# A change to a kernel

A Trainium2 kernel in Tile. Each change is traced through the code before it is run; then its result is given, and at the end why.

## The inputs

From the reference program:

~~~python
D_MODEL = 1024
BATCH = 1
SEQ = 128
DEPTH = 1
DEC_BATCH = 1
DEC_SEQ = 512
PAST_LEN = 128
GRID_W = 64
N_MIXERS = 2
BRANCH_WIDTH = D_MODEL
N_FOURIER_GROUPS = 4
HEAD_DIM = 64
N_HEADS = BRANCH_WIDTH // HEAD_DIM
N_KV_HEADS = 4
GQA_GROUP = N_HEADS // N_KV_HEADS
KV_WIDTH = N_KV_HEADS * HEAD_DIM
WINDOW = 128
BLOCK = 128
ROPE_THETA = 10000.0
EPS = 1e-6
NEG_INF = -1e30
kernel_name = "hybrid_fnet_swa_dit_step"
_drawn_inputs = setup_inputs
def setup_inputs(seed: int = 0) -> dict:
    key = jax.random.key(seed)
    ks = jax.random.split(key, 24)
    f32 = jnp.float32
    D, E = D_MODEL, BRANCH_WIDTH
    nrm = lambda k, shape, s: jax.random.normal(k, shape, f32) * s
    return {
        "x_prompt": nrm(ks[0], (BATCH, SEQ, D), 1.0),
        "x_sample": nrm(ks[1], (DEC_BATCH, DEC_SEQ, D), 1.0),
        "cache_k_l1": nrm(ks[2], (DEC_BATCH, PAST_LEN, N_KV_HEADS, HEAD_DIM), 1.0),
        "cache_v_l1": nrm(ks[3], (DEC_BATCH, PAST_LEN, N_KV_HEADS, HEAD_DIM), 1.0),
        "c": nrm(ks[4], (DEC_BATCH, D), 1.0),
        "c_ctx": nrm(ks[5], (D,), 1.0),
        "norm_w_l0": 1.0 + nrm(ks[6], (D,), 0.02),
        "w_mod_l0": nrm(ks[7], (D, 3 * D), 0.5 * D ** -0.5),
        "b_mod_l0": nrm(ks[8], (3 * D,), 0.02),
        "w_in_l0": nrm(ks[9], (D, 2 * E), D ** -0.5),
        "w_out_l0": nrm(ks[10], (E, D), E ** -0.5),
        "norm_w_l1": 1.0 + nrm(ks[11], (D,), 0.02),
        "w_mod_l1": nrm(ks[12], (D, 3 * D), 0.5 * D ** -0.5),
        "b_mod_l1": nrm(ks[13], (3 * D,), 0.02),
        "w_in_l1": nrm(ks[14], (D, 2 * E + 2 * KV_WIDTH), D ** -0.5),
        "q_norm_w_l1": 1.0 + nrm(ks[15], (HEAD_DIM,), 0.02),
        "k_norm_w_l1": 1.0 + nrm(ks[16], (HEAD_DIM,), 0.02),
        "sink_l1": nrm(ks[17], (N_HEADS,), 0.5),
        "w_out_l1": nrm(ks[18], (E, D), E ** -0.5),
    }
def setup_inputs(seed=0):
    import zlib
    import numpy as np
    out = dict(_drawn_inputs(seed))
    spreads = {}
    factors = {'norm_w_l0': 8.0, 'b_mod_l0': 4.866}
    for name, (base, spread) in spreads.items():
        noise = np.random.default_rng([zlib.crc32(name.encode()), seed]).standard_normal(out[name].shape)
        drawn = base * np.exp(spread * noise) if base else spread * noise
        out[name] = __import__('jax').numpy.asarray(drawn.astype(out[name].dtype))
    for name, factor in factors.items():
        out[name] = (out[name] * factor).astype(out[name].dtype)
    return out
~~~

## The kernel

This version passes the check below.

~~~python
from contextlib import ExitStack
import numpy as np
import concourse.bass as bass
import concourse.tile as tile
from concourse import mybir
from concourse._compat import with_exitstack
F32 = mybir.dt.float32
F32R = mybir.dt.float32r
F16 = mybir.dt.float16
AF = mybir.ActivationFunctionType
ALU = mybir.AluOpType
PSUM = bass.MemoryType.PSUM
P = 128
D = 1024
SL = 512
SC = 128
T = SL + SC
X_SHIFT, X_CTX, X_LAT, X_SIN = 0, 2, 67, 324
X_END = 642
X_COLS = 644
KT = D // P
G = 4
EPS = 1e-6
X_BITS = 8
T_BITS = 23
DESCALE = 2.0 ** -(X_BITS + T_BITS)
BINS = np.concatenate([4 * np.arange(64), 4 * np.arange(64) + 2, 2 * np.arange(128) + 1])
ORDER_L = np.concatenate([BINS, [256], 512 - BINS[1:]])
ORDER_C = np.concatenate([np.arange(64), [64], 128 - np.arange(1, 64)])
ORDER_K = np.concatenate([np.arange(128), [128], 256 - np.arange(1, 128)])
ORDER_E = np.concatenate([256 * g + ORDER_K for g in range(G)])
C_EE, C_EO, C_O0, C_O1, C_CT = 0, 128, 256, 512, 768
C_SEQ = 898
C_COS, C_SIN, C_ALT, C_ODD = 0, 128, 256, 384
C_CH = 896
C_SEL, C_KV, C_MISC = 0, 2, 4
def seq_tables():
    def cs(bins, rows, n):
        ang = 2 * np.pi * ((rows[:, None] * bins[None, :]) % n) / n
        return np.cos(ang), np.sin(ang)
    s = np.arange(128)
    out = np.zeros((P, C_SEQ))
    c, q = cs(4 * np.arange(64), s, 512)
    q[:, 0] = np.where(s % 2 == 0, 1.0, -1.0)
    out[:, C_EE : C_EE + 128] = np.concatenate([c, q], 1)
    c, q = cs(4 * np.arange(64) + 2, s, 512)
    out[:, C_EO : C_EO + 128] = np.concatenate([c, q], 1)
    for base, at in ((0, C_O0), (128, C_O1)):
        c, q = cs(2 * np.arange(128) + 1, s + base, 512)
        out[:, at : at + 256] = np.concatenate([c, q], 1)
    out *= 2.0**T_BITS / np.sqrt(512 * 256.0)
    c, q = cs(np.arange(64), ORDER_C, 128)
    q[:, 0] = np.where(ORDER_C % 2 == 0, 1.0, -1.0)
    out[:, C_CT : C_CT + 128] = np.concatenate([c, q], 1) * (2.0**T_BITS / np.sqrt(128 * 256.0))
    return out
def channel_tables():
    out = np.zeros((P, C_CH))
    k = np.arange(128)
    ang = 2 * np.pi * ((k[:, None] * k[None, :]) % 256) / 256
    out[:, C_COS : C_COS + 128] = np.cos(ang)
    out[:, C_SIN : C_SIN + 128] = -np.sin(ang)
    out[:, C_ALT] = np.where(k % 2 == 0, 1.0, -1.0)
    for g in range(G):
        for row in (g, 4 + g, 32 + g, 36 + g):
            out[row, C_ODD + 128 * g : C_ODD + 128 * g + 128] = np.where(k % 2 == 0, 0.0, -2.0)
    return out.astype(np.float32)
def misc_tables():
    out = np.zeros((P, C_MISC))
    for j in range(4):
        out[32 * j, C_SEL] = 1.0
        out[32 * j + 1, C_SEL + 1] = 1.0
    out[:, C_KV] = 128 / np.sqrt(128 * 256.0)
    out[:, C_KV + 1] = 512 / np.sqrt(512 * 256.0)
    return out.astype(np.float32)
@with_exitstack
def fourier_step(ctx: ExitStack, tc: tile.TileContext, a):
    nc = tc.nc
    ctx.enter_context(tc.manual_schedule(engines={mybir.EngineType.PE, mybir.EngineType.SP}))
    const = ctx.enter_context(tc.tile_pool(name="const", bufs=1))
    xpool = ctx.enter_context(tc.tile_pool(name="xpool", bufs=KT))
    wpool = ctx.enter_context(tc.tile_pool(name="wpool", bufs=7))
    mpool = ctx.enter_context(tc.tile_pool(name="mpool", bufs=4))
    tmp = ctx.enter_context(tc.tile_pool(name="tmp", bufs=2))
    acc_ps = ctx.enter_context(tc.tile_pool(name="acc_ps", bufs=1, space=PSUM))
    side_ps = ctx.enter_context(tc.tile_pool(name="side_ps", bufs=3, space=PSUM))
    p1_cm = tc.tile_pool(name="p1", bufs=1)
    p1 = p1_cm.__enter__()
    def bank(name):
        return side_ps.tile([P, 512], F32, tag="side", name=name)
    small = const.tile([P, 6 * KT + C_MISC + 4 * KT], F32, name="small")
    misc = small[:, 6 * KT : 6 * KT + C_MISC]
    w_mid = small[:, 6 * KT + C_MISC :].rearrange("p (k g) -> p k g", g=G)
    ident = const.tile([P, P], F32, name="ident")
    sel = misc[:, C_SEL : C_SEL + 2]
    H = D // 2
    xn = [p1.tile([P, D], F32, name=f"xn{i}") for i in range(5)]
    for i in (0, 2, 1):
        nc.sync.dma_start(xn[i], a["x_nat"][i])
    for h in range(2):
        nc.sync.dma_start(xn[3][:, H * h : H * h + H], a["x_nat"][3][:, H * h : H * h + H])
    nc.sync.dma_start(small, a["small"])
    wm = {}
    def load_mod(k):
        for q in range(2):
            wm[k, q] = mpool.tile([P, 4, 256], F32, name=f"wm{k}_{q}", tag="wm")
            nc.sync.dma_start(wm[k, q], a["w_mod"][k, :, 4 * q : 4 * q + 4, :])
    load_mod(0)
    nc.sync.dma_start(xn[4], a["x_nat"][4])
    seq_h = const.tile([P, C_SEQ], F16, name="seq_h")
    seq_l = const.tile([P, C_SEQ], F16, name="seq_l")
    for t, src in ((seq_h, a["seq_h"]), (seq_l, a["seq_l"])):
        nc.sync.dma_start(t, src)
    raw, wsplit = {}, {}
    def load_piece(n):
        if n < 48:
            c, k = divmod(n, KT)
            src = a["w_in"][c, k] if c < 4 else a["w_out"][c - 4, k]
            raw[n] = wpool.tile([P, 512], F32, name=f"ws{n}", tag="ws", bufs=5)
            nc.sync.dma_start(raw[n], src)
    def fold_piece(n):
        if n < 16:
            t = raw[n]
            raw[n] = wpool.tile([P, 512], F32, name=f"wf{n}", tag="wf", bufs=2)
            nc.vector.tensor_tensor(raw[n][:, 0:256], t[:, 0:256], t[:, 256:512], op=ALU.add)
            nc.vector.tensor_tensor(raw[n][:, 256:512], t[:, 0:256], t[:, 256:512], op=ALU.subtract)
    def high_piece(n):
        if n < 48:
            hi = wpool.tile([P, 512], F32R, name=f"wh{n}", tag="wh")
            nc.scalar.copy(hi, raw[n])
            wsplit[n] = (hi, None)
    def low_piece(n):
        if n < 48:
            t, hi = raw.pop(n), wsplit[n][0]
            lo = wpool.tile([P, 512], F32R, name=f"wl{n}", tag="wl")
            nc.vector.tensor_tensor(lo, t, hi, op=ALU.subtract)
            wsplit[n] = (hi, lo)
    def split_piece(n):
        fold_piece(n)
        high_piece(n)
        low_piece(n)
    load_piece(0)
    nc.sync.dma_start(ident, a["ident"])
    load_mod(1)
    load_piece(1)
    mhalf = const.tile([P, 2], F32, name="mhalf")
    warm = const.tile([P, 1], F32, name="warm")
    cs = const.tile([P, KT, 32], F32, name="cs")
    b_zero = const.tile([P, 2, X_SIN], F32, name="b_zero")
    mid = const.tile([40, X_SIN], F32R, name="mid")
    w_mid_s = const.tile([P, KT, 2 * G], F32R, name="w_mid_s")
    nc.gpsimd.memset(mhalf, -0.5)
    nc.scalar.activation(warm, mhalf[:, 0:1], AF.Silu)
    nc.gpsimd.memset(cs, 0.0)
    nc.gpsimd.memset(b_zero, 0.0)
    nc.gpsimd.tensor_copy(mid, b_zero[0:40, 0, :])
    nw = small[:, 2 * KT : 3 * KT]
    b_shift = small[:, 3 * KT : 4 * KT]
    b_scale = const.tile([P, KT], F32, name="b_scale")
    nw2 = const.tile([P, KT], F32, name="nw2")
    kv = misc[:, C_KV : C_KV + 2]
    def condition():
        for j in range(2):
            nc.scalar.activation(cs[:, :, j], small[:, j * KT : (j + 1) * KT], AF.Silu)
        nc.gpsimd.tensor_scalar(b_scale, small[:, 4 * KT : 5 * KT], 1.0, None, ALU.add)
        nc.gpsimd.tensor_scalar(nw2, nw, DESCALE, None, ALU.mult)
        nc.gpsimd.tensor_copy(w_mid_s[:, :, 0:G], w_mid)
        nc.gpsimd.tensor_tensor(w_mid_s[:, :, G : 2 * G], w_mid, w_mid_s[:, :, 0:G], op=ALU.subtract)
    ss = const.tile([P, 6], F32, name="ss")
    r256 = const.tile([P, 5], F32, name="r256")
    c1, c0 = 2.0 ** (-2 * X_BITS) / D, EPS * 2.0 ** (-2 * X_BITS)
    junk = p1.tile([P, D], mybir.dt.bfloat16, name="junk")
    def square(i, c0, c1, at):
        nc.scalar.activation(
            junk[:, c0:c1], xn[i][:, c0:c1], AF.Square, accum_out=ss[:, at : at + 1]
        )
    def square_dve(i, at):
        t = p1.tile([P, D], F32, name="squares")
        nc.vector.scalar_tensor_tensor(
            t, xn[i], 1.0, xn[i], ALU.mult, ALU.mult, accum_out=ss[:, at : at + 1]
        )
    v = const.tile([P, 5], F32, name="v")
    def mean(i, at, plus=c0):
        nc.gpsimd.tensor_scalar(v[:, i : i + 1], ss[:, at : at + 1], c1, plus, ALU.mult, ALU.add)
    def rms(i, j):
        cols = slice(i, j, 2)
        nc.gpsimd.tensor_tensor(r256[:, cols], v[:, cols], mhalf[:, 0 : (j - i + 1) // 2], op=ALU.pow)
    fold = {
        n: [p1.tile([P, D], F16, name=f"{n}_{q}") for q in "hl"] for n in ("aa", "ab", "b0", "b1", "c")
    }
    part = {n: p1.tile([P, H], F32, name=n) for n in ("y0", "y1", "b0", "b1", "s0", "s1", "aa", "ab")}
    def at_half(c0, c1):
        return slice(c0 % H, c0 % H + c1 - c0)
    def fold_scale(i, c0, c1, dve=False):
        y, x, r = part[f"y{i}"][:, at_half(c0, c1)], xn[i + 2][:, c0:c1], r256[:, i + 2 : i + 3]
        if dve:
            nc.vector.tensor_scalar(y, x, r, None, ALU.mult)
        else:
            nc.scalar.activation(y, x, AF.Identity, scale=r)
    def fold_pair(i, c0, c1):
        y, b, s = (part[n][:, at_half(c0, c1)] for n in (f"y{i}", f"b{i}", f"s{i}"))
        x, r = xn[i][:, c0:c1], r256[:, i : i + 1]
        nc.vector.scalar_tensor_tensor(s, x, r, y, ALU.mult, ALU.add)
        nc.vector.scalar_tensor_tensor(b, x, r, y, ALU.mult, ALU.subtract)
    def fold_sum(c0, c1):
        to = at_half(c0, c1)
        s0, s1, aa, ab = (part[n][:, to] for n in ("s0", "s1", "aa", "ab"))
        nc.vector.tensor_tensor(aa, s0, s1, op=ALU.add)
        nc.vector.tensor_tensor(ab, s0, s1, op=ALU.subtract)
    NAMES = ("b0", "b1", "aa", "ab")
    def fold_high(c0, c1, names=NAMES):
        for n in names:
            nc.scalar.copy(fold[n][0][:, c0:c1], part[n][:, at_half(c0, c1)])
    def fold_low(c0, c1, names=NAMES):
        for n in names:
            hi, lo = (x[:, c0:c1] for x in fold[n])
            nc.vector.tensor_tensor(lo, part[n][:, at_half(c0, c1)], hi, op=ALU.subtract)
    def fold_ctx(c0, c1):
        hi, lo = (x[:, c0:c1] for x in fold["c"])
        r = r256[:, 4:5]
        nc.scalar.activation(hi, xn[4][:, c0:c1], AF.Identity, scale=r)
        nc.vector.scalar_tensor_tensor(lo, xn[4][:, c0:c1], r, hi, ALU.mult, ALU.subtract)
    sh = const.tile([P, KT, 2], F32, name="sh")
    a2 = const.tile([P, KT, 2], F32, name="a2")
    a8 = const.tile([P, KT, 2], F32, name="a8")
    sh2 = const.tile([P, KT, 2], F32, name="sh2")
    mods = {}
    idle = const.tile([P, 512], F16, name="idle")
    def warm_up(out, n):
        for _ in range(n):
            nc.tensor.matmul(out, idle[:, 0:P], idle, start=True, stop=True)
    def modulate(k):
        pm = bank(f"pm{k}")
        if k == 0:
            warm_up(pm, 9)
        for ko in range(KT):
            j = ko % 4
            if k == 0 and ko == 4:
                warm_up(bank("warm"), 4)
            nc.tensor.matmul(
                pm[32 * j : 32 * j + 32, 0:256], cs[:, ko, :], wm[k, ko // 4][:, j, :],
                start=ko < 4, stop=ko >= 4,
            )
        t = tmp.tile([P, 256], F32, name="part")
        nc.scalar.copy(t, pm[:, 0:256])
        mods[k] = (pm, t)
    def scale_shift(k):
        pm, t = mods.pop(k)
        m = pm[:, 256:260]
        for j in range(2):
            nc.tensor.matmul(
                m[:, 2 * j : 2 * j + 2], t[:, 128 * j : 128 * j + 128], sel, start=True, stop=True
            )
        nc.vector.tensor_scalar(
            a2[:, k, :], m[:, 0:2], b_scale[:, k : k + 1], nw2[:, k : k + 1], ALU.add, ALU.mult
        )
        nc.vector.tensor_scalar(sh[:, k, :], m[:, 2:4], b_shift[:, k : k + 1], None, ALU.add)
        xh = xpool.tile([P, X_COLS], F32R, name=f"xh{k}", tag="ah")
        xl = xpool.tile([P, X_COLS], F32R, name=f"xl{k}", tag="al")
        xs[k] = (xh, xl)
        nc.gpsimd.tensor_tensor(sh2[:, k, :], sh[:, k, :], kv, op=ALU.mult)
        nc.gpsimd.tensor_copy(xh[:, 0:2], sh2[:, k, :])
        nc.gpsimd.tensor_tensor(xl[:, 0:2], sh2[:, k, :], xh[:, 0:2], op=ALU.subtract)
    xs, seqs = {}, {}
    ctx_ps = {}
    def seq_products(k, out, terms):
        kk = slice(P * k, P * k + P)
        jobs = []
        for name, at, width in terms:
            hi, lo = fold[name]
            jobs += [(hi, seq_h, at, width), (lo, seq_h, at, width)]
        jobs += [(fold[name][0], seq_l, at, width) for name, at, width in terms]
        for n, (x_, t_, at, width) in enumerate(jobs):
            nc.tensor.matmul(
                out, x_[:, kk], t_[:, at : at + width], start=n == 0, stop=n == len(jobs) - 1
            )
    def sequence(k):
        pl = bank(f"pl{k}")
        view = pl.rearrange("p (q n) -> p q n", q=2)
        seq_products(k, view[:, :, 128:256], [("b0", C_O0, 256), ("b1", C_O1, 256)])
        seq_products(k, view[:, :, 0:64], [("aa", C_EE, 128)])
        seq_products(k, view[:, :, 64:128], [("ab", C_EO, 128)])
        pc = bank(f"pc{k}")
        seq_products(k, pc[:, 0:130], [("c", C_CT, 130)])
        seqs[k] = (pl, pc)
    def pair(x):
        first = x[:, X_CTX : X_CTX + 65]
        return bass.AP(
            first.tensor, first.offset, [first.ap[0], [X_COLS - X_CTX - 65, 2], first.ap[1]]
        )
    def evacuate(k):
        pl, pc = seqs.pop(k)
        cv = pc[:, 0:130].rearrange("p (q n) -> p q n", q=2)
        sl, sc = a2[:, k, 1:2], a2[:, k, 0:1]
        lat = [x[:, X_LAT : X_LAT + SL] for x in xs[k]]
        ctx = [pair(x) for x in xs[k]]
        nc.scalar.activation(lat[0], pl, AF.Identity, scale=sl)
        nc.scalar.activation(ctx[0], cv, AF.Identity, scale=sc)
        nc.vector.scalar_tensor_tensor(lat[1], pl, sl, lat[0], ALU.mult, ALU.subtract)
        nc.vector.scalar_tensor_tensor(ctx[1], cv, sc, ctx[0], ALU.mult, ALU.subtract)
    accs = {}
    def chunk(c):
        if c not in accs:
            accs[c] = [acc_ps.tile([P, 512], F32, name=f"acc{c}_{f}", tag=f"acc{f}") for f in range(5)]
            if c == 5:
                accs[c].append(bank("acc5_5"))
        return accs[c]
    def three(n, act):
        (wh, wl), (xh, xl) = wsplit[n], act
        return ((wh, xh), (wl, xh), (wh, xl))
    def product_u(n, f):
        c, k = divmod(n, KT)
        cols = slice(0, X_SIN) if f < 2 else slice(X_SIN, X_END)
        acc = chunk(c)[f][:, 0 : cols.stop - cols.start]
        for i, (w_, x_) in enumerate(three(n, xs[k])):
            nc.tensor.matmul(
                acc, w_[:, P * f : P * f + P], x_[:, cols],
                start=k == 0 and i == 0, stop=k == KT - 1 and i == 2,
            )
    def product_mid(k):
        acc = chunk(0)[4][0 : 2 * G, 0:X_SIN]
        for i, x_ in enumerate(xs[k]):
            nc.tensor.matmul(
                acc, w_mid_s[:, k, :], x_[:, 0:X_SIN],
                start=k == 0 and i == 0, stop=k == KT - 1 and i == 1,
            )
    def product(n, f, act, cols=slice(0, SL)):
        c, k = divmod(n, KT)
        acc = chunk(c)[f][:, cols] if cols.start == 0 else chunk(c)[5][:, cols]
        for i, (w_, x_) in enumerate(three(n, act)):
            nc.tensor.matmul(
                acc, w_[:, P * f : P * f + P], x_[:, cols],
                start=k == 0 and i == 0, stop=k == KT - 1 and i == 2,
            )
    def product_ctx(n, act):
        c, k = divmod(n, KT)
        acc = chunk(c)[4]
        for i, (w_, x_) in enumerate(three(n, act)):
            nc.tensor.matmul(
                acc, x_[:, SL:T], w_, start=k == 0 and i == 0, stop=k == KT - 1 and i == 2
            )
    ch_h = const.tile([P, C_CH], F32R, name="ch_h")
    ch_l = const.tile([P, 2 * P], F32R, name="ch_l")
    chs = {}
    def load_channel_tables():
        chs["raw"] = p1.tile([P, C_CH], F32, name="ch")
        nc.sync.dma_start(chs["raw"], a["ch"])
    def split_channel_tables():
        t = chs.pop("raw")
        nc.scalar.copy(ch_h, t)
        nc.vector.tensor_tensor(ch_l, t[:, 0 : 2 * P], ch_h[:, 0 : 2 * P], op=ALU.subtract)
    late = {}
    def open_late():
        p1_cm.__exit__(None, None, None)
        p2 = ctx.enter_context(tc.tile_pool(name="p2", bufs=KT))
        late["xt"] = late["u"] = p2
        late["yl"] = [p2.tile([P, SL], F32, name=f"yl{e}", tag="y") for e in range(KT)]
        late["yc"] = p2.tile([P, KT, SC], F32, name="yc", bufs=1)
    us = {}
    def shift_u(acc):
        dc = acc[:, X_CTX : X_LAT + 1 : X_LAT - X_CTX]
        t = tmp.tile([P, 2], F32, name="dc")[0 : acc.shape[0]]
        nc.vector.tensor_copy(t, acc[:, 0:2])
        nc.vector.tensor_tensor(dc, dc, t, op=ALU.add)
    def split_u(c, f):
        g = 2 * c + f % 2
        if f < 2:
            shift_u(accs[c][f])
            us[g] = [late["u"].tile([P, X_END], F32R, name=f"u{q}{g}", tag="u") for q in "hl"]
        cols = slice(X_CTX, X_SIN) if f < 2 else slice(X_SIN, X_END)
        src = accs[c][f][:, X_CTX:X_SIN] if f < 2 else accs[c][f][:, 0 : X_END - X_SIN]
        hi, lo = (x[:, cols] for x in us[g])
        nc.scalar.copy(hi, src)
        nc.vector.tensor_tensor(lo, src, hi, op=ALU.subtract)
    def split_mid():
        acc = accs[0][4][0 : 2 * G, :]
        shift_u(acc)
        src = acc[:, X_CTX:X_SIN]
        hi, lo = (mid[p : p + 2 * G, X_CTX:X_SIN] for p in (0, 32))
        nc.scalar.copy(hi, src)
        nc.vector.tensor_tensor(lo, src, hi, op=ALU.subtract)
    def transform(out, at, uh, ul, last=True):
        tb = slice(at, at + P)
        nc.tensor.matmul(out, ch_h[:, tb], uh, start=True, stop=False)
        nc.tensor.matmul(out, ch_h[:, tb], ul, start=False, stop=False)
        nc.tensor.matmul(out, ch_l[:, tb], uh, start=False, stop=last)
    def middle(out, g):
        tb = slice(C_ODD + P * g, C_ODD + P * g + P)
        nc.tensor.matmul(out, ch_h[0:40, tb], mid[:, X_CTX:X_SIN], start=False, stop=True)
    def alternate(out, uh, ul):
        tb = slice(C_ALT, C_ALT + P)
        nc.tensor.matmul(out, ch_h[:, tb], uh, start=True, stop=False)
        nc.tensor.matmul(out, ch_h[:, tb], ul, start=False, stop=True)
    def channel(g):
        pa, pb, pe = bank(f"pa{g}"), bank(f"pb{g}"), bank(f"pe{g}")
        uh, ul = us.pop(g)
        cos, sin = slice(X_CTX, X_SIN), slice(X_SIN, X_END)
        w = X_SIN - X_CTX
        transform(pb[:, 0 : X_END - X_SIN], C_SIN, uh[:, sin], ul[:, sin])
        transform(pa[:, 0:w], C_COS, uh[:, cos], ul[:, cos], False)
        middle(pa[:, 0:w], g)
        alternate(pe[:, 0:w], uh[:, cos], ul[:, cos])
        bs = b_zero[:, g % 2, :]
        nc.scalar.copy(bs[:, 66:321], pb[:, 0:255])
        nc.scalar.copy(bs[:, 1:64], pb[:, 255:318])
        y1, y2 = late["yl"][2 * g], late["yl"][2 * g + 1]
        c1, c2 = late["yc"][:, 2 * g, :], late["yc"][:, 2 * g + 1, :]
        nc.vector.tensor_tensor(y1[:, 0:257], pa[:, 65:w], bs[:, 65:w], op=ALU.add)
        nc.vector.tensor_tensor(y2[:, 0:257], pa[:, 65:w], bs[:, 65:w], op=ALU.subtract)
        nc.vector.tensor_tensor(c1[:, 0:65], pa[:, 0:65], bs[:, 0:65], op=ALU.add)
        nc.vector.tensor_tensor(c2[:, 0:65], pa[:, 0:65], bs[:, 0:65], op=ALU.subtract)
        nc.scalar.copy(y1[:, 257:512], y2[:, 1:256])
        nc.scalar.copy(y2[:, 257:512], y1[:, 1:256])
        nc.scalar.copy(y2[0:1, 0:257], pe[0:1, 65:w])
        nc.scalar.copy(y2[0:1, 257:512], pe[0:1, 66:321])
        nc.scalar.copy(c2[0:1, 0:65], pe[0:1, 0:65])
    def mirror_context():
        y1, y2 = late["yc"][:, 0::2, :], late["yc"][:, 1::2, :]
        nc.vector.tensor_copy(y2[:, :, 65:128], y1[:, :, 1:64])
        nc.vector.tensor_copy(y1[:, :, 65:128], y2[:, :, 1:64])
        nc.vector.tensor_copy(y1[0:1, :, 65:128], y1[0:1, :, 1:64])
        nc.vector.tensor_copy(y2[0:1, :, 65:128], y2[0:1, :, 1:64])
    turned = {}
    def turn_copy(c):
        turned[c] = tmp.tile([P, 512], F32, name=f"turn{c}", tag="turn")
        nc.scalar.copy(turned[c], accs[c][4])
    def turn(c):
        pt, t = bank(f"turned{c}"), turned.pop(c)
        for e in range(4):
            nc.tensor.transpose(pt[:, 128 * e : 128 * e + 128], t[:, 128 * e : 128 * e + 128], ident)
        return pt
    rb = const.tile([P, T], F32, name="rb")
    xt, hs = {}, {}
    def spread_rms(i):
        pr = bank(f"pr{i}")
        for j in range(4 * i, min(4 * i + 4, 5)):
            nc.tensor.matmul(
                pr[:, P * (j % 4) : P * (j % 4) + P],
                r256[:, j : j + 1].to_broadcast([P, P]), ident, start=True, stop=True,
            )
        if i == 1:
            nc.scalar.copy(rb[:, SL:T], pr[:, 0:P])
        chs["pr"] = pr
    def spread_rms_copy():
            rt = tmp.tile([P, T], F32, name="rt", tag="t", bufs=4)
            nc.scalar.copy(rt[:, 0:SL], chs.pop("pr"))
            for at, src in (
                (0, rt[:, 0:256:4]), (64, rt[:, 2:256:4]), (128, rt[:, 1:256:2]),
                (256, rt[:, 256:257]), (257, rt[:, 508:256:-4]), (320, rt[:, 510:256:-4]),
                (384, rt[:, 511:256:-2]),
            ):
                nc.gpsimd.tensor_copy(rb[:, at : at + src.shape[-1]], src)
    def load_tokens(k):
        xt[k] = late["xt"].tile([P, T], F32, name=f"xt{k}", tag="xt")
        nc.sync.dma_start(xt[k], a["x_t"][k])
    def plain(k):
        hh = xpool.tile([P, X_COLS], F32R, name=f"hh{k}", tag="ah")
        hl = xpool.tile([P, X_COLS], F32R, name=f"hl{k}", tag="al")
        t1 = tmp.tile([P, T], F32, name="t1", tag="t", bufs=4)
        for j, cols in ((1, slice(0, SL)), (0, slice(SL, T))):
            s, b = a8[:, k, j : j + 1], sh[:, k, j : j + 1]
            nc.vector.scalar_tensor_tensor(
                t1[:, cols], xt[k][:, cols], s, rb[:, cols], ALU.mult, ALU.mult
            )
            nc.scalar.activation(hh[:, cols], t1[:, cols], AF.Identity, bias=b)
            nc.vector.scalar_tensor_tensor(
                hl[:, cols], t1[:, cols], b, hh[:, cols], ALU.add, ALU.subtract
            )
        hs[k] = (hh, hl)
    ys, zs = {}, {}
    def silu_z(c):
        for f in range(4):
            zs[f] = tmp.tile([P, SL], F32, name=f"z{f}", tag="t", bufs=4)
            nc.scalar.activation(zs[f], accs[c][f], AF.Silu)
    def mix(c, f):
        y = late["yl"][4 * (c - 2) + f]
        nc.vector.tensor_tensor(y, y, zs[f], op=ALU.mult)
    def mix_ctx(c):
        pt = turn(c)
        zc = tmp.tile([P, 4, SC], F32, name="zc", tag="turn")
        nc.scalar.activation(zc.rearrange("p e n -> p (e n)"), pt, AF.Silu)
        y = late["yc"][:, 4 * (c - 2) : 4 * (c - 2) + 4, :]
        nc.vector.tensor_tensor(y, y, zc, op=ALU.mult)
    def split_y(e):
        yh = xpool.tile([P, X_COLS], F32R, name=f"yh{e}", tag="ah")
        yl = xpool.tile([P, X_COLS], F32R, name=f"yl{e}", tag="al")
        for src, cols in ((late["yl"][e], slice(0, SL)), (late["yc"][:, e, :], slice(SL, T))):
            nc.scalar.copy(yh[:, cols], src)
            nc.vector.tensor_tensor(yl[:, cols], src, yh[:, cols], op=ALU.subtract)
        ys[e] = (yh, yl)
    gate = const.tile([P, KT], F32, name="gate")
    ones = const.tile([P, P], F32, name="ones")
    ones_r = const.tile([P, P], F32R, name="ones_r")
    nc.gpsimd.memset(ones, 1.0)
    nc.gpsimd.tensor_copy(ones_r, ones)
    gacc, xc, wg = {}, {}, {}
    def load_gate(ko):
        wg[ko] = mpool.tile([P, D], F32, name=f"wg{ko}", tag="wm")
        nc.sync.dma_start(wg[ko], a["w_gate"][ko])
    def gate_products(ko):
        w = wg.pop(ko)
        if ko == 0:
            for n in range(2):
                for j in range(2):
                    gacc[j, n] = late["u"].tile([P, X_END], F32, name=f"gacc{j}{n}", tag="u")[:, 0:512]
                    nc.gpsimd.memset(gacc[j, n], 0.0)
                    nc.sync.dma_start(gacc[j, n][0:1, :], a["b_gate"][:, 512 * n : 512 * n + 512])
                xc[n] = late["u"].tile([P, X_END], F32, name=f"xc{n}", tag="u")[:, 0:512]
                nc.sync.dma_start(xc[n], a["x_nat"][4][:, 512 * n : 512 * n + 512])
        for n in range(2):
            for j in range(2):
                t = gacc[j, n]
                nc.vector.scalar_tensor_tensor(
                    t, w[:, 512 * n : 512 * n + 512], cs[:, ko, j : j + 1], t, ALU.mult, ALU.add
                )
    gb = {}
    def split_gates():
        for n in range(2):
            hi = tmp.tile([P, 512], F32R, name=f"gh{n}", tag="g")
            lo = tmp.tile([P, 512], F32R, name=f"gl{n}", tag="g")
            nc.scalar.copy(hi, gacc[0, n])
            nc.vector.tensor_tensor(lo, gacc[0, n], hi, op=ALU.subtract)
            gb[n] = (hi, lo)
    def gates():
        pg = bank("pg")
        for d in range(KT):
            nc.tensor.matmul(
                pg[:, d : d + 1], gacc[1, d // 4][:, P * (d % 4) : P * (d % 4) + P], ones[:, 0:1],
                start=True, stop=True,
            )
        nc.vector.tensor_copy(gate, pg[:, 0:KT])
        for n in range(2):
            pb = bank(f"pgb{n}")
            hi, lo = gb[n]
            nc.tensor.matmul(pb, ones_r, hi, start=True, stop=False)
            nc.tensor.matmul(pb, ones_r, lo, start=False, stop=True)
            gb[n] = late["u"].tile([P, X_END], F32, name=f"gb{n}", tag="u")[:, 0:512]
            nc.scalar.copy(gb[n], pb)
    def finish(c, f, cols=slice(0, SL)):
        d = 4 * (c - 4) + f
        w = cols.stop - cols.start
        o = tmp.tile([P, SL], F32, name="o", tag="t", bufs=4)
        nc.vector.scalar_tensor_tensor(
            o[:, 0:w], accs[c][f if cols.start == 0 else 5][:, cols], gate[:, d : d + 1], xt[d][:, cols], ALU.mult, ALU.add
        )
        nc.sync.dma_start(a["out_l"][P * d : P * d + P, cols], o[:, 0:w])
    def finish_ctx(c):
        o = tmp.tile([P, 512], F32, name="oc", tag="t", bufs=4)
        nc.vector.tensor_tensor(o, accs[c][4], gb[c - 4], op=ALU.mult)
        nc.vector.tensor_tensor(o, o, xc[c - 4], op=ALU.add)
        nc.sync.dma_start(a["out_c"][:, 512 * (c - 4) : 512 * (c - 4) + 512], o)
    early = ExitStack()
    early.enter_context(
        tc.manual_schedule(
            engines={mybir.EngineType.Activation, mybir.EngineType.DVE, mybir.EngineType.Pool}
        )
    )
    square(0, 0, D, 0)
    mean(0, 0)
    nc.gpsimd.memset(idle, 0.0)
    square(2, 0, D, 2)
    mean(2, 2)
    rms(0, 3)
    square_dve(1, 1)
    mean(1, 1)
    square(3, 0, H, 3)
    mean(3, 3)
    square(3, H, D, 5)
    mean(3, 5, v[:, 3:4])
    rms(1, 4)
    condition()
    fold_scale(0, 0, P, True)
    fold_pair(0, 0, P)
    fold_scale(1, 0, P, True)
    fold_pair(1, 0, P)
    fold_sum(0, P)
    fold_high(0, P)
    fold_low(0, P)
    modulate(0)
    square(4, 0, D, 4)
    mean(4, 4)
    rms(4, 5)
    fold_ctx(0, 2 * P)
    load_mod(2)
    load_piece(2)
    fold_scale(0, P, 2 * P, True)
    fold_pair(0, P, 2 * P)
    fold_scale(1, P, 2 * P, True)
    sequence(0)
    scale_shift(0)
    split_piece(0)
    evacuate(0)
    spread_rms(0)
    fold_scale(0, 2 * P, H)
    fold_scale(1, 2 * P, H)
    fold_pair(1, P, 2 * P)
    fold_sum(P, 2 * P)
    fold_high(P, 2 * P)
    fold_low(P, 2 * P)
    fold_pair(0, 2 * P, H)
    hooks = {}
    def at(n, i, fn, *args):
        hooks.setdefault((n, i), []).append((fn, args))
    def tile_cols(k, m=2):
        return P * k, P * k + P * m
    for n in range(48):
        at(n, 0, load_piece, n + 3 if n < 8 else n + 4)
        if n == 8:
            at(n, 0, load_piece, 11)
        if n > 7:
            at(n, 1, split_piece, n + 2)
    for n in range(KT):
        k = n + 1
        t = n + 2 - n % 2
        if n > 0:
            at(n, 0, low_piece, n + 1)
            if t < KT and n % 2:
                at(n, 0, fold_high, *tile_cols(t - 1 + 1))
        if k < KT:
            if n == 0:
                at(n, 0, fold_piece, 1)
                at(n, 0, high_piece, 1)
            at(n, 0, modulate, k)
            if k + 2 < KT:
                at(n, 0, load_mod, k + 2)
            if n == 0:
                at(n, 0, low_piece, 1)
            at(n, 1, sequence, k)
            at(n, 1, scale_shift, k)
            if n == 0:
                at(n, 1, spread_rms_copy)
                at(n, 1, fold_pair, 1, 2 * P, H)
            at(n, 1, evacuate, k)
            if n == 0:
                at(n, 1, fold_sum, *tile_cols(2))
                at(n, 1, fold_high, *tile_cols(2))
                at(n, 1, fold_low, *tile_cols(2))
            at(n, 1, fold_piece, n + 2)
            at(n, 1, high_piece, n + 2)
        at(n, 4, product_mid, n)
    for n in (1, 3):
        at(n, 2, fold_scale, 0, *tile_cols(n + 3))
        at(n, 2, fold_scale, 1, *tile_cols(n + 3))
        at(n + 1, 1, fold_pair, 0, *tile_cols(n + 3))
        at(n + 1, 1, fold_pair, 1, *tile_cols(n + 3))
        at(n + 1, 2, fold_sum, *tile_cols(n + 3))
        at(n + 1, 2, fold_high, *tile_cols(n + 3))
        at(n + 1, 3, fold_low, *tile_cols(n + 3))
    at(0, 3, fold_ctx, 2 * P, H)
    at(1, 3, fold_ctx, H, D)
    at(7, 2, split_piece, 9)
    at(3, 5, spread_rms, 1)
    def plain_scale():
        nc.gpsimd.tensor_scalar(a8, a2, 2.0**-X_BITS / DESCALE, None, ALU.mult)
    at(3, 0, load_channel_tables)
    at(5, 5, split_channel_tables)
    at(7, 5, open_late)
    at(7, 5, plain_scale)
    for k in range(KT):
        at(9 + k, 5, load_tokens, k)
        at(14 + k, 2, plain, k)
    for c in range(2):
        n = 8 * c + 8
        for f in range(4):
            at(n, 0, split_u, c, f)
    at(9, 0, split_mid)
    for g in range(G):
        at(17 + 2 * g, 2, channel, g)
    at(23, 3, mirror_context)
    for ko in range(KT):
        at(22 + ko, 5, load_gate, ko)
        at(24 + ko, 3, gate_products, ko)
    at(34, 2, split_gates)
    at(37, 2, gates)
    for c in (2, 3):
        n = 8 * c + 8
        at(n, 0, silu_z, c)
        at(n, 0, turn_copy, c)
        for f in range(4):
            at(n, 1, mix, c, f)
            at(n + 1 + f, 0, split_y, 4 * (c - 2) + f)
        at(n, 3, mix_ctx, c)
    for f in range(4):
        at(40, 0, finish, 4, f)
    at(40, 0, finish_ctx, 4)
    def run(n, i):
        for fn, args in hooks.get((n, i), ()):
            fn(*args)
    whole, halves = (slice(0, SL),), (slice(0, SL // 2), slice(SL // 2, SL))
    acts = {2: hs, 3: hs, 4: ys, 5: ys}
    for n in range(44):
        c, k = divmod(n, KT)
        if n == 8:
            early.close()
        for i in range(5):
            run(n, i)
            if i < 4 and c < 2:
                product_u(n, i)
            elif i < 4:
                for cols in halves if c == 5 and i == 3 else whole:
                    product(n, i, acts[c][k], cols)
        if c > 1:
            product_ctx(n, acts[c][k])
        run(n, 5)
    last = range(44, 48)
    for n in last:
        if n in raw:
            split_piece(n)
    for n in last:
        product_ctx(n, ys[n % KT])
    finish_ctx(5)
    for f in range(4):
        for cols in whole if f < 3 else halves:
            for n in last:
                product(n, f, ys[n % KT], cols)
            finish(5, f, cols)
def layout(x_prompt, x_sample, c, c_ctx, norm_w, w_mod, b_mod, w_in, w_out):
    f = lambda v: np.asarray(v)
    xs, xp = f(x_sample)[0], f(x_prompt)[0][ORDER_C]
    col = lambda v: f(v).reshape(KT, P).T
    b = f(b_mod)
    wm = f(w_mod).reshape(KT, P, 3, D)
    ss = np.stack([wm[:, :, 1], wm[:, :, 0]], 2).reshape(KT, P, 2, KT, P)
    ss = ss.transpose(3, 1, 0, 2, 4).reshape(KT, P, KT, 2 * P)
    order_u = ORDER_E.reshape(2, 2, 2, P).transpose(0, 2, 1, 3).reshape(D)
    order_in = np.concatenate([order_u, D + ORDER_E])
    cat = np.ascontiguousarray
    seq = seq_tables()
    seq_h = seq.astype(np.float16)
    return {
        "small": cat(
            np.concatenate(
                [
                    col(c_ctx), col(f(c)[0]), col(norm_w), col(b[:D]), col(b[D : 2 * D]),
                    col(b[2 * D :]), misc_tables(),
                    f(w_in)[:, 128:D:256].reshape(KT, P, G).transpose(1, 0, 2).reshape(P, KT * G),
                ],
                1,
            )
        ),
        "x_nat": cat(np.concatenate([xs, xp]).reshape(5, P, D)),
        "x_t": cat(np.concatenate([xs[ORDER_L], xp]).T.reshape(KT, P, T)),
        "w_mod": cat(ss),
        "w_gate": cat(wm[:, :, 2]),
        "b_gate": cat(b[2 * D :].reshape(1, D)),
        "w_in": cat(f(w_in)[:, order_in].reshape(KT, P, 4, 512).transpose(2, 0, 1, 3)),
        "w_out": cat(f(w_out)[ORDER_E].reshape(KT, P, 2, 512).transpose(2, 0, 1, 3)),
        "seq_h": seq_h,
        "seq_l": (seq - seq_h).astype(np.float16),
        "ch": channel_tables(),
        "ident": np.eye(P, dtype=np.float32),
    }
def kernel(
    x_prompt, x_sample, c, c_ctx, norm_w_l0, w_mod_l0, b_mod_l0, w_in_l0, w_out_l0, **unused
):
    import concourse.bacc as bacc
    from concourse.bass_utils import run_bass_kernel_spmd as run
    arrays = layout(
        x_prompt, x_sample, c, c_ctx, norm_w_l0, w_mod_l0, b_mod_l0, w_in_l0, w_out_l0
    )
    nc = bacc.Bacc("TRN2", target_bir_lowering=False, num_devices=1)
    args, maps = {}, {}
    for name, v in arrays.items():
        maps[f"in_{name}"] = v
        args[name] = nc.dram_tensor(
            f"in_{name}", v.shape, mybir.dt.from_np(v.dtype), kind="ExternalInput"
        ).ap()
    args["out_l"] = nc.dram_tensor("out_l", (D, SL), F32, kind="ExternalOutput").ap()
    args["out_c"] = nc.dram_tensor("out_c", (SC, D), F32, kind="ExternalOutput").ap()
    with tile.TileContext(nc) as tc:
        fourier_step(tc, args)
    r = run(nc, [maps], core_ids=[0]).results[0]
    y_sample = np.empty((1, SL, D), np.float32)
    y_sample[0, ORDER_L] = r["out_l"].T
    y_prompt = np.empty((1, SC, D), np.float32)
    y_prompt[0, ORDER_C] = r["out_c"]
    return y_prompt, y_sample, None, None
~~~

## The check

Each version is built for the chip and then run in the instruction-level simulator with its race detector on. The run must end, and the outputs must be finite and agree with the reference within bounds. A version can fail by a data race, a semaphore race, a deadlock, NaN or inf, wrong values, a read of memory that it has not written, or a refusal by the build. The simulator fills memory that was never written with NaN and refuses most reads of bytes that still belong to an earlier tile. Tile gives a tile its slot at its first write; tiles of one tag take their slots in the order in which the code first writes them, while other ready work may be reordered; a deadlock over slots is found when the kernel is built. The race detector takes semaphore waits and drains, with what follows from them, as order. Queue order serves between TensorE's matmuls and transposes, except in the row-tile case below; on another engine it does not order a compute instruction's write after an earlier compute instruction's read, whatever the distance. It also counts as data races, when nothing orders them, two engines on one PSUM bank and 32-partition quadrant, reads included; two matmuls from different row tiles of one tiling mode into one bank and quadrant; and two Pool instructions in which different Q7 cores both read or both write the same 16 partitions, the cores being counted from each operand's start partition. A wait on an engine's compute instruction covers its earlier compute instructions. Most reads of SBUF or PSUM bytes last written under another tensor's name are refused, padding included.

## Change 1, to the kernel above

~~~diff
--- before.py
+++ after.py
@@ -99,17 +99,17 @@
     for h in range(2):
         nc.sync.dma_start(xn[3][:, H * h : H * h + H], a["x_nat"][3][:, H * h : H * h + H])
     nc.sync.dma_start(small, a["small"])
+    seq_h = const.tile([P, C_SEQ], F16, name="seq_h")
+    seq_l = const.tile([P, C_SEQ], F16, name="seq_l")
+    nc.sync.dma_start(seq_h, a["seq_h"])
+    nc.sync.dma_start(xn[4], a["x_nat"][4])
     wm = {}
     def load_mod(k):
         for q in range(2):
             wm[k, q] = mpool.tile([P, 4, 256], F32, name=f"wm{k}_{q}", tag="wm")
             nc.sync.dma_start(wm[k, q], a["w_mod"][k, :, 4 * q : 4 * q + 4, :])
     load_mod(0)
-    nc.sync.dma_start(xn[4], a["x_nat"][4])
-    seq_h = const.tile([P, C_SEQ], F16, name="seq_h")
-    seq_l = const.tile([P, C_SEQ], F16, name="seq_l")
-    for t, src in ((seq_h, a["seq_h"]), (seq_l, a["seq_l"])):
-        nc.sync.dma_start(t, src)
+    nc.sync.dma_start(seq_l, a["seq_l"])
     raw, wsplit = {}, {}
     def load_piece(n):
         if n < 48:
@@ -139,9 +139,9 @@
         high_piece(n)
         low_piece(n)
     load_piece(0)
-    nc.sync.dma_start(ident, a["ident"])
     load_mod(1)
     load_piece(1)
+    nc.sync.dma_start(ident, a["ident"])
     mhalf = const.tile([P, 2], F32, name="mhalf")
     warm = const.tile([P, 1], F32, name="warm")
     cs = const.tile([P, KT, 32], F32, name="cs")
@@ -306,12 +306,13 @@
         return accs[c]
     def three(n, act):
         (wh, wl), (xh, xl) = wsplit[n], act
-        return ((wh, xh), (wl, xh), (wh, xl))
-    def product_u(n, f):
+        return ((wh, xh), (wh, xl), (wl, xh))
+    def product_u(n, f, passes=range(3)):
         c, k = divmod(n, KT)
         cols = slice(0, X_SIN) if f < 2 else slice(X_SIN, X_END)
         acc = chunk(c)[f][:, 0 : cols.stop - cols.start]
-        for i, (w_, x_) in enumerate(three(n, xs[k])):
+        for i in passes:
+            w_, x_ = three(n, xs[k])[i]
             nc.tensor.matmul(
                 acc, w_[:, P * f : P * f + P], x_[:, cols],
                 start=k == 0 and i == 0, stop=k == KT - 1 and i == 2,
@@ -568,35 +569,51 @@
     mean(3, 5, v[:, 3:4])
     rms(1, 4)
     condition()
-    fold_scale(0, 0, P, True)
-    fold_pair(0, 0, P)
+    fold_scale(0, 0, H, True)
+    fold_pair(0, 0, H)
+    fold_high(0, P, ("b0",))
+    square(4, 0, D, 4)
+    mean(4, 4)
+    rms(4, 5)
     fold_scale(1, 0, P, True)
     fold_pair(1, 0, P)
     fold_sum(0, P)
-    fold_high(0, P)
+    fold_high(0, P, ("b1", "aa", "ab"))
     fold_low(0, P)
     modulate(0)
-    square(4, 0, D, 4)
-    mean(4, 4)
-    rms(4, 5)
-    fold_ctx(0, 2 * P)
     load_mod(2)
     load_piece(2)
-    fold_scale(0, P, 2 * P, True)
-    fold_pair(0, P, 2 * P)
-    fold_scale(1, P, 2 * P, True)
+    fold_ctx(0, P)
+    scale_shift(0)
     sequence(0)
-    scale_shift(0)
-    split_piece(0)
+    fold_piece(0)
+    fold_scale(1, P, 2 * P)
+    high_piece(0)
     evacuate(0)
-    spread_rms(0)
-    fold_scale(0, 2 * P, H)
+    low_piece(0)
     fold_scale(1, 2 * P, H)
     fold_pair(1, P, 2 * P)
     fold_sum(P, 2 * P)
     fold_high(P, 2 * P)
     fold_low(P, 2 * P)
-    fold_pair(0, 2 * P, H)
+    fold_ctx(P, 2 * P)
+    for i in range(3):
+        for f in range(4):
+            product_u(0, f, (i,))
+    fold_piece(1)
+    high_piece(1)
+    modulate(1)
+    sequence(1)
+    scale_shift(1)
+    fold_pair(1, 2 * P, H)
+    low_piece(1)
+    evacuate(1)
+    fold_sum(2 * P, H)
+    fold_high(2 * P, H)
+    fold_low(2 * P, H)
+    product_mid(0)
+    fold_piece(2)
+    high_piece(2)
     hooks = {}
     def at(n, i, fn, *args):
         hooks.setdefault((n, i), []).append((fn, args))
@@ -608,51 +625,41 @@
             at(n, 0, load_piece, 11)
         if n > 7:
             at(n, 1, split_piece, n + 2)
-    for n in range(KT):
+    for n in range(1, KT):
         k = n + 1
-        t = n + 2 - n % 2
-        if n > 0:
-            at(n, 0, low_piece, n + 1)
-            if t < KT and n % 2:
-                at(n, 0, fold_high, *tile_cols(t - 1 + 1))
+        at(n, 0, low_piece, n + 1)
         if k < KT:
-            if n == 0:
-                at(n, 0, fold_piece, 1)
-                at(n, 0, high_piece, 1)
             at(n, 0, modulate, k)
-            if k + 2 < KT:
-                at(n, 0, load_mod, k + 2)
-            if n == 0:
-                at(n, 0, low_piece, 1)
+            if k + 1 < KT:
+                at(n, 0, load_mod, k + 1)
+            at(n, 1, scale_shift, k)
             at(n, 1, sequence, k)
-            at(n, 1, scale_shift, k)
-            if n == 0:
-                at(n, 1, spread_rms_copy)
-                at(n, 1, fold_pair, 1, 2 * P, H)
+            at(n, 1, fold_piece, n + 2)
             at(n, 1, evacuate, k)
-            if n == 0:
-                at(n, 1, fold_sum, *tile_cols(2))
-                at(n, 1, fold_high, *tile_cols(2))
-                at(n, 1, fold_low, *tile_cols(2))
-            at(n, 1, fold_piece, n + 2)
             at(n, 1, high_piece, n + 2)
         at(n, 4, product_mid, n)
     for n in (1, 3):
-        at(n, 2, fold_scale, 0, *tile_cols(n + 3))
-        at(n, 2, fold_scale, 1, *tile_cols(n + 3))
-        at(n + 1, 1, fold_pair, 0, *tile_cols(n + 3))
-        at(n + 1, 1, fold_pair, 1, *tile_cols(n + 3))
-        at(n + 1, 2, fold_sum, *tile_cols(n + 3))
-        at(n + 1, 2, fold_high, *tile_cols(n + 3))
-        at(n + 1, 3, fold_low, *tile_cols(n + 3))
-    at(0, 3, fold_ctx, 2 * P, H)
-    at(1, 3, fold_ctx, H, D)
-    at(7, 2, split_piece, 9)
-    at(3, 5, spread_rms, 1)
+        at(n - 1, 5, fold_scale, 0, *tile_cols(n + 3))
+        at(n - 1, 5, fold_scale, 1, *tile_cols(n + 3))
+        at(n, 0, fold_pair, 0, *tile_cols(n + 3))
+        at(n, 1, fold_pair, 1, *tile_cols(n + 3))
+        at(n, 2, fold_high, *tile_cols(n + 3), ("b0", "b1"))
+        at(n + 1, 0, fold_sum, *tile_cols(n + 3))
+        at(n + 1, 0, fold_low, *tile_cols(n + 3), ("b0", "b1"))
+        at(n + 1, 1, fold_high, *tile_cols(n + 3), ("aa", "ab"))
+        at(n + 1, 1, fold_low, *tile_cols(n + 3), ("aa", "ab"))
+    at(1, 2, fold_ctx, 2 * P, H)
+    at(4, 2, fold_ctx, H, D)
+    at(6, 2, fold_piece, 9)
+    at(6, 2, high_piece, 9)
+    at(7, 2, low_piece, 9)
+    at(8, 2, spread_rms, 0)
+    at(8, 2, spread_rms_copy)
+    at(9, 2, spread_rms, 1)
     def plain_scale():
         nc.gpsimd.tensor_scalar(a8, a2, 2.0**-X_BITS / DESCALE, None, ALU.mult)
     at(3, 0, load_channel_tables)
-    at(5, 5, split_channel_tables)
+    at(6, 5, split_channel_tables)
     at(7, 5, open_late)
     at(7, 5, plain_scale)
     for k in range(KT):
@@ -694,7 +701,8 @@
         for i in range(5):
             run(n, i)
             if i < 4 and c < 2:
-                product_u(n, i)
+                if n:
+                    product_u(n, i)
             elif i < 4:
                 for cols in halves if c == 5 and i == 3 else whole:
                     product(n, i, acts[c][k], cols)
~~~

### Trace

1. Hunks in order.
 - Loads: `seq_h`, `xn[4]` and `ident` move in the SP queue. Same tiles, same sources.
 - `three`: order becomes (wh,xh), (wh,xl), (wl,xh), and `product_u` takes `passes`. Touches accumulator banks acc0 to acc5 and the start/stop flags.
 - Prologue: `fold_scale(0, 0, H, True)` and `fold_pair(0, 0, H)` are widened, `square(4, ...)` moves up, `fold_ctx` is split into (0, P) and (P, 2P), and `scale_shift` goes before `sequence`. The work of n = 0 (piece 0 products, modulate, sequence and evacuate for k = 1, `product_mid(0)`, piece 2) is written inline. Touches `part`, `fold`, tags side, wm, ws, wf, wh, wl.
 - Hooks: the loop begins at n = 1, `load_mod(k + 1)` replaces `load_mod(k + 2)`, second-half folds are rescheduled, and `fold_ctx` goes to (1, 2) and (4, 2). Piece 9 is split over (6, 2) and (7, 2), `spread_rms` goes to (8, 2) and (9, 2), and `split_channel_tables` to (6, 5).
 - Main loop: `product_u` is skipped at n = 0.

2. Loads. Does any reader come before its load in code order? `seq_h` and `seq_l` are first read in `sequence(0)`, `xn[4]` in `square(4, 0, D, 4)`, `ident` in `spread_rms(0)` at (8, 2). All come after the `dma_start` lines, so the completion waits are generated.

3. `three` and `passes`. For n = 0 the prologue runs i = 0 for f = 0..3, then i = 1, then i = 2. `start=k == 0 and i == 0` fires once per f, and each f has its own tag `acc{f}`, hence its own bank. The Trainium skill's PSUM page says a first_mm clears the whole 2 KiB bank on the quadrants it writes. With one group per bank here, no other group's bits are cleared. Stop is at k = 7, i = 2, still the last in order. `product_mid` uses tag acc4 and its own enumeration. The order of the three terms does not change the sum beyond rounding.

4. The tag wm with bufs=4. Loads: k = 0 (2 tiles), k = 1 (2 tiles), then `load_mod(2)` after `modulate(0)`. At n = 1 `modulate(2)` precedes `load_mod(3)`, whose slots were those of k = 1, read by `modulate(1)` in the prologue. At n = 5 `load_mod(7)` is issued; at n = 6, k + 1 = 8 stops it. Every k from 0 to 7 is loaded once, before its modulate.

5. The tag side, three banks. pm0 and warm take two; `scale_shift(0)` now reads pm0 before `sequence(0)`. Then pl0 takes the third and pc0 the slot of pm0, which is released by `a2` and `sh` reads that come earlier in code. Next come pm1 in warm's bank, then pl1 and pc1 in those of pl0 and pc0, after `evacuate(0)`. No slot waits on a later instruction.

6. Weight pieces. Pieces 0, 1, 2 are loaded, folded and made high in the prologue; `low_piece(2)` is at (1, 0). At (n, 1) piece n + 2 is folded, so n = 1 gives 3 and n = 6 gives 8. Piece 9 is folded at (6, 2), with raw 9 loaded at (6, 0) by `load_piece, n + 3`. The wf tag then holds 8 and 9, two slots; `low_piece(8)` is at (7, 0) and `low_piece(9)` at (7, 2). Piece 10 comes at (8, 1). Every piece is complete before its product.

7. `fold` columns for b0, b1, aa, ab. Columns 0 to 128 and 128 to 256 are complete before `sequence(0)` and `sequence(1)`. Columns 256 to 512: `fold_pair(1, 2 * P, H)`, `fold_sum`, `fold_high`, `fold_low` stand in the prologue, ahead of `sequence(2)`. Columns 512 to 768: scale at (0, 5), pairs at (1, 0) and (1, 1), high of b0/b1 at (1, 2), sum and low at (2, 0), the aa/ab pieces at (2, 1). `sequence(4)` is at (3, 1). Columns 768 to 1024 end at (4, 1), and `sequence(6)` is at (5, 1). The `part` halves reused by `at_half` were consumed earlier in code. These four names hold.

8. `fold["c"]` needs the same check. `sequence(k)` calls `seq_products(k, pc[:, 0:130], [("c", C_CT, 130)])`, with `kk = slice(P * k, P * k + P)`, so k = 0 reads 0:128, k = 1 reads 128:256, k = 2 reads 256:384, k = 3 reads 384:512. The only writer is `fold_ctx(c0, c1)`, on `fold["c"]` at c0:c1.
 - `fold_ctx(0, P)` precedes `sequence(0)`; `fold_ctx(P, 2 * P)` precedes `sequence(1)`. Both close.
 - `sequence(2)`: in `for n in range(1, KT)`, n = 1 gives k = 2 and `at(n, 1, sequence, k)`, so it runs from `run(1, 1)`.
 - Columns 256:512 are written by `at(1, 2, fold_ctx, 2 * P, H)`, which runs from `run(1, 2)`.
 The main loop calls `run(n, i)` for i = 0, 1, 2 in turn, so `sequence(2)` is traced before that write. Is anything else filling 256:384 of c? `fold_high` and `fold_low` take names from `NAMES`, which lacks "c", and there is no memset on it. Nothing does.

9. Can scheduling rescue it? Dependencies follow code order: the write comes later and becomes a write after the matmul's read, so it waits for that read. PE is in the manual schedule, and Activation and DVE are too until `early.close()` at n = 8. The matmuls of `sequence(2)` therefore read `c_h[:, 256:384]` and `c_l[:, 256:384]` while those bytes have never been written. The tile itself already has its slot from `fold_ctx(0, P)`, so the slot does not stall; the bytes are simply unwritten.

10. The same at the second half: `at(4, 2, fold_ctx, H, D)` against `sequence(4)` from `run(3, 1)`, reading 512:640, and `sequence(5)` from `run(4, 1)`, reading 640:768. Both reads precede the write. The first fault met is still at n = 1.

11. Remaining moves. `split_channel_tables` at (6, 5) precedes `open_late` at (7, 5), and `ch` is loaded at (3, 0). `spread_rms(0)` at (8, 2) sets `chs["pr"]`, which `spread_rms_copy` pops in the same hook list; `spread_rms(1)` at (9, 2) writes `rb[:, SL:T]`. `plain(0)` at (14, 2) reads `rb` later. `r256` is in `const`, not in p1, so the closing of p1 does not touch it. These close.

12. Weighing. The certain fault, on every schedule, is `sequence(2)` reading columns 256:384 of `fold["c"]` before their only writer. It would spread NaN through pc2 into the context columns if the read were let through, so NaN is the second possibility. The direct description is a read of memory not yet written, and that is the expected first failure; no race or deadlock stands ahead of it.

Verdict before the run: it reads memory that it has not written, or goes out of bounds (chance of passing: 3 in 100).

### Result

The version read memory that it had not written, or went out of bounds.

~~~text
RuntimeError: Attempt to read data for sbuf tensor c_h_137 (id: 41) accessed memory that's uninitialized
~~~

## Trying a fix

Step 8 found this fault: `c_h_137` is the high half of `fold["c"]`, whose columns 256:384 `sequence(2)` reads at (1, 1), ahead of their writer at (1, 2). Step 10 names the same slip at (4, 2). A repair must trace both `fold_ctx` calls before `sequence(2)` and `sequence(4)`.

~~~diff
--- before.py
+++ after.py
@@ -649,6 +649,6 @@
         at(n + 1, 1, fold_high, *tile_cols(n + 3), ("aa", "ab"))
         at(n + 1, 1, fold_low, *tile_cols(n + 3), ("aa", "ab"))
-    at(1, 2, fold_ctx, 2 * P, H)
-    at(4, 2, fold_ctx, H, D)
+    at(1, 0, fold_ctx, 2 * P, H)
+    at(2, 2, fold_ctx, H, D)
     at(6, 2, fold_piece, 9)
     at(6, 2, high_piece, 9)
~~~

Columns 256:512 of c are now written at (1, 0), before `sequence(2)` at (1, 1), and columns 512:1024 at (2, 2), before `sequence(4)` at (3, 1). The inputs `xn[4]` and `r256[:, 4:5]` are ready from the prologue, and no tile or slot is added. The remaining risk is a second fault in the rescheduled side banks, weight pieces or `part` halves; recounting their order shows each release ahead of its reuse. Chance of passing: 90 in 100.

The patched version passed the check.

The run confirms that with both `fold_ctx` calls moved up, the read at (1, 1) finds written columns and nothing else fails. It does not test the two moved lines apart, so neither is proven alone, and the patched version was not run on a chip. The patch cures the fault: every reader now follows its writer. It gives up only the later places of the two folds; `at(3, 0, fold_ctx, H, D)` would also precede `sequence(4)`.

## Why change 1 failed

A write traced after a read cannot serve it: the write only becomes a write after that read. This follows from the code order in which dependencies are drawn. The kernel before the change was protected by `at(0, 3, fold_ctx, 2 * P, H)` and `at(1, 3, fold_ctx, H, D)`, ahead of their readers. A chip would be harmed (not run): the matmuls would take leftover SBUF bytes into the context result.

The trace in hindsight. Step 8 decided it, by setting the 128-column slice for k = 2 against the only writer of `fold["c"]` and the order of `run(1, 1)` and `run(1, 2)`.

Step 1 is wrong in "accumulator banks acc0 to acc5": the accumulator tags stop at acc4. `product_u` is called with f = 0 to 3, so it reaches acc0 to acc3. `three` also serves `product` and `product_ctx`, which reach acc4 and, for chunk 5, a sixth accumulator that is a side bank, `bank("acc5_5")`.

Step 5's placement of each tile in a particular side bank is a guess; the printed lines give only the order of first writes.

The second fault of step 10 holds by the code but was never reached in the failing version, whose run stopped at an earlier read. It is absent from the patched version, where `at(2, 2, fold_ctx, H, D)` precedes `sequence(4)` at (3, 1).

To carry over. When the production of a tile's column ranges is rescheduled through numbered hooks, list for each range the hook that writes it and the first hook that reads it, counting registration order within one hook.
